# A change to a kernel

A Trainium2 kernel in raw Bass. Each change is traced through the code before it is run; then its result is given, and at the end why.

## The inputs

From the reference program:

~~~python
D_MODEL = 1024
BATCH = 1
SEQ = 1024
DEPTH = 2
DEC_BATCH = 1
DEC_SEQ = 64
PAST_LEN = 256
CHUNK = 64
QBLOCK = 128
ROPE_THETA = 500000.0
EPS = 1e-6
HEAD_DIM = 64
ROT_DIM = HEAD_DIM // 4
A_HEADS = 8
A_KV_HEADS = 2
IDX_HEADS = 8
IDX_DIM = 32
IDX_ROT = IDX_DIM // 4
TOPK_MAX = 256
B_HEADS = 8
Q_RANK = 256
KV_RANK = 128
B_NOPE = 64
B_ROPE = 32
B_VDIM = 64
C_HEADS = 8
D_HEADS = 8
D_FF = 2816
CONV_W = 3
N_EVEN = (DEPTH + 1) // 2
N_ODD = DEPTH // 2
EVEN_SPLIT = [A_HEADS * HEAD_DIM, A_KV_HEADS * HEAD_DIM, A_KV_HEADS * HEAD_DIM,
              IDX_HEADS * IDX_DIM, IDX_DIM, IDX_HEADS, Q_RANK, KV_RANK, B_ROPE]
ODD_SPLIT = [C_HEADS * HEAD_DIM] * 3 + [C_HEADS] + [D_HEADS * HEAD_DIM] * 3
EVEN_IN = sum(EVEN_SPLIT)
ODD_IN = sum(ODD_SPLIT)
EVEN_MIX = A_HEADS * HEAD_DIM + B_HEADS * B_VDIM
ODD_MIX = (C_HEADS + D_HEADS) * HEAD_DIM
kernel_name = 'hybrid_dsa_mla_fox_stickbreak_convffn_step'
~~~

The reference program's inputs, by name, type and shape:

~~~text
x_prompt: float32 [1, 1024, 1024]
x_sample: float32 [1, 64, 1024]
cache_a_k: float32 [1, 1, 256, 2, 64]
cache_a_v: float32 [1, 1, 256, 2, 64]
cache_a_idx_k: float32 [1, 1, 256, 32]
cache_b_latent: float32 [1, 1, 256, 128]
cache_b_rope: float32 [1, 1, 256, 32]
cache_c_k: float32 [1, 1, 256, 8, 64]
cache_c_v: float32 [1, 1, 256, 8, 64]
cache_c_logf: float32 [1, 1, 256, 8]
cache_d_k: float32 [1, 1, 256, 8, 64]
cache_d_v: float32 [1, 1, 256, 8, 64]
state_ffn_conv: float32 [2, 1, 2, 2816]
g_mix: float32 [2, 1024]
g_ffn: float32 [2, 1024]
g_final: float32 [1024]
w_in_even: float32 [1, 1024, 1480]
g_b_q: float32 [1, 256]
g_b_kv: float32 [1, 128]
w_b_uq: float32 [1, 256, 768]
w_b_ukv: float32 [1, 128, 1024]
w_o_even: float32 [1, 1024, 1024]
w_in_odd: float32 [1, 1024, 3080]
b_forget: float32 [1, 8]
w_o_odd: float32 [1, 1024, 1024]
w_up: float32 [2, 1024, 5632]
w_conv: float32 [2, 3, 2816]
b_conv: float32 [2, 2816]
w_down: float32 [2, 2816, 1024]
~~~

## The kernel

This version passes the check below. Parts that the changes do not touch are left out, as marked.

~~~python
from contextlib import ExitStack
import concourse.bass as bass
from concourse import mybir
F32 = mybir.dt.float32
F32R = mybir.dt.float32r
BF16 = mybir.dt.bfloat16
ALU = mybir.AluOpType
ACT = mybir.ActivationFunctionType
AX_X = mybir.AxisListType.X
ds = bass.ds
P = 128
D = 1024
KD = D // P
SEQ, DEC, PAST = 1024, 64, 256
NT = SEQ // P
TOK = SEQ + DEC
KEYS = SEQ + PAST + DEC
OWN = SEQ + PAST
KT = NT + PAST // P + 1
EPS = 1e-6
HD = 64
# ... lines 22 to 30 left out
FROM = 1
class Phase:
# ... lines 33 to 39 left out
    def sb(self, name, shape, dt=F32):
        return self.ctx.enter_context(self.nc.sbuf_tensor(f"{self.name}_{name}", shape, dt))
    def ps(self, name, shape=(P, 512), dt=F32):
        return self.ctx.enter_context(self.nc.psum_tensor(f"{self.name}_{name}", list(shape), dt))
    def sem(self, name):
        s = self.ctx.enter_context(self.nc.semaphore(f"{self.name}_{name}"))
        self.sems.append(s)
        return s
    def block(self):
        def reset(eng, share):
            for s in self.sems[share::4]:
                eng.sem_clear(s)
                eng.sem_inc(s, FROM)
# ... lines 53 to 74 left out
def key_tile(t):
    return (P * (t + 1), 0) if t < NT else (PAST + DEC, SEQ)
# ... lines 77 to 92 left out
class Norm:
    def __init__(self, ph, nc, consts, x, g_dram, hn=None, hf=None):
        self.nc, self.x = nc, x
        self.ident = consts["ident"]
# ... lines 97 to 103 left out
        self.tp = [ph.ps("ht0"), ph.ps("ht1")]
# ... lines 105 to 116 left out
    def act_square(self, act, i, x_sem, x_val):
        act.wait_ge(x_sem, FROM + x_val)
        act.wait_ge(self.hn_ready, FROM + i)
        self.nc.scalar.activation(self.junk[:], self.x, ACT.Square, scale=D ** -0.5,
                                  accum_out=self.stat[:, 0:1]).then_inc(self.ssq, 1)
    def act_root(self, act, i):
        act.wait_ge(self.ssq, FROM + i + 1)
        self.nc.scalar.activation(self.stat[:, 1:2], self.stat[:, 0:1], ACT.Sqrt, bias=self.eps[:]).then_inc(self.rt, 1)
    def dve_norm(self, dve, i):
        v = self.nc.vector
        dve.wait_ge(self.rt, FROM + i + 1)
        v.reciprocal(self.stat[:, 2:3], self.stat[:, 1:2]).then_inc(self.rinv, 1)
# ... lines 129 to 164 left out
def projection(nc, dram, consts, kind, x_src, g_dram, w_dram, dst, out):
    even, fox = kind == "even", kind == "c"
# ... lines 167 to 172 left out
    ident = consts["ident"]
    with Phase(nc, f"proj_{kind}") as ph:
        sb, sem = ph.sb, ph.sem
# ... lines 176 to 188 left out
        w_in = [sem(f"w_in{j}") for j in range(nl)]
# ... lines 190 to 222 left out
        def _(sp):
            def load_w(c):
# ... lines 225 to 227 left out
                sp.dma_start(landing[c % nl], w_dram[k * P:(k + 1) * P, w0:w0 + ww]).then_inc(w_in[c % nl], 16)
# ... lines 229 to 235 left out
            def store(i):
                n, pre, r0 = (DEC, "s", 0) if is_last(i) else (P, "p", i * P)
                def put(name, src):
                    sp.dma_start(rows(out[f"{pre}_{name}"], r0, n), src).then_inc(stored, 16)
# ... lines 240 to 255 left out
            for b in range(2):
# ... lines 257 to 264 left out
                else:
                    sp.dma_start(rows4[:, b].rearrange("p a n -> p (a n)"),
                                 dram[f"cache_{kind}_k"][0, 0, r].rearrange("t g d -> t (g d)")).then_inc(cache_in, 16)
                    sp.dma_start(dst["v"][:, NT + b, :],
                                 dram[f"cache_{kind}_v"][0, 0, r].rearrange("t g d -> t (g d)")).then_inc(cache_in, 16)
# ... lines 270 to 289 left out
        def _(act):
            s = nc.scalar
            s.preload_act_table_set("sqrt_and_others")
            def split_w(c):
                k, w0 = c // nw, (c % nw) * ww
                act.wait_ge(w_in[c % nl], FROM + 16 * (c // nl + 1))
                s.activation(whi[:, k, w0:w0 + ww], landing[c % nl], ACT.Copy).then_inc(w_hi, 1)
            def cache():
                for b in range(2):
                    act.wait_ge(cache_tp, FROM + b + 1)
                    c0 = SEQ + b * P
                    if even:
# ... lines 302 to 304 left out
                        s.activation(dst["krT"][64:96, c0:c0 + P], mm[b][64:96, 3 * P:4 * P], ACT.Copy).then_inc(cache_cp, 1)
# ... lines 306 to 315 left out
            def feature_major(i):
                n, q, kk, _ = span(i)
                act.wait_ge(tq_ready, FROM + ntq * i + 1)
                s.activation(dst["qaT" if even else "qT"][:, :, q], tq[0][:].rearrange("p (c t) -> p c t", c=4)[:, :, 0:n],
                             ACT.Copy, scale=HD ** -0.5).then_inc(tq_act, 1)
# ... lines 321 to 334 left out
            def up_query_T(i):
                for g in range(2):
# ... lines 337 to 339 left out
                    s.activation(qbT[:, 4 * g:4 * g + 4, :], tq[g][0:96, :].rearrange("p (h t) -> p h t", h=4),
                                 ACT.Copy, scale=96 ** -0.5).then_inc(qbT_ready, 1)
# ... lines 342 to 351 left out
            for i, slot in steps(act):
# ... lines 353 to 370 left out
                if even:
                    act.wait_ge(dve_step, FROM + i)
                    s.activation(norm.junk[:, 0:QR], proj[:, 1064:1320], ACT.Square, scale=QR ** -0.5,
                                 accum_out=nst[:, 0:1]).then_inc(sq_done, 1)
                    s.activation(norm.junk[:, QR:QR + KVR], proj[:, 1320:1448], ACT.Square, scale=KVR ** -0.5,
                                 accum_out=nst[:, 1:2]).then_inc(sq_done, 1)
                    act.wait_ge(sq_done, FROM + 2 * i + 2)
                    s.activation(nst[:, 2:4], nst[:, 0:2], ACT.Sqrt, bias=norm.eps[:]).then_inc(rt_done, 1)
# ... lines 379 to 387 left out
        def rope(v, dve, i, src, tab, nh, hd, off, half, cnt):
# ... lines 389 to 399 left out
            v.tensor_tensor(x2, r[2], r[3], ALU.add).then_inc(dve_rope, 1)
# ... lines 401 to 403 left out
        def _(dve):
# ... lines 405 to 421 left out
            def latents(i):
                dve.wait_ge(rt_done, FROM + i + 1)
                v.reciprocal(nst[:, 4:6], nst[:, 2:4]).then_inc(rr_done, 1)
# ... lines 425 to 480 left out
        def _(pe):
# ... lines 482 to 492 left out
            def transposes(i):
# ... lines 494 to 510 left out
                t.transpose(tq[1][0:96, 3 * P:4 * P], stage[:, P:P + 96], ident[:]).then_inc(tq_ready, 1)
# ... lines 512 to 534 left out
            for b in range(2):
# ... lines 536 to 540 left out
                else:
                    for c in range(4):
                        last = t.transpose(mm[b][:, c * P:(c + 1) * P], rows4[:, b, c, :], ident[:])
# ... lines 544 to 564 left out
                up_query(NT)
                up_query_T(NT)
TILES = NT + 1
def queries(t):
    return DEC if t == NT else P
def blocks(t, g):
    w = key_tile(t)[0]
    return [(b, min(P, w - b * P)) for b in range(4 * g, min(4 * g + 4, (w + P - 1) // P))]
TOPK_TILES = [(t, NT + 1 - t) for t in range(2, NT // 2 + 1)]
EARLY = [16, 8, 4]
TOPK_TURN = [(TOPK_P // 8 - e) // 4 for e in EARLY]
TURN = sorted((j / n, c) for c, n in enumerate(TOPK_TURN) for j in range(n))
class TopRounds:
    def __init__(self, ph, nc, work):
        self.nc, self.work = nc, work
        self.best = ph.sb("best", [P, 2, 8])
        self.found, self.gone = ph.sem("top_found"), ph.sem("top_gone")
    def round(self, dve, m, pair):
        v = self.nc.vector
        for i, t in enumerate(pair):
            if m or i:
                dve.wait_ge(self.gone, FROM + 2 * m + i - 1)
            v.max(self.best[:, i, :], self.work[t][:]).then_inc(self.found, 1)
        for i, t in enumerate(pair):
            dve.wait_ge(self.found, FROM + 2 * m + i + 1)
            v.match_replace(self.work[t][:], self.best[:, i, :], self.work[t][:], GONE).then_inc(self.gone, 1)
PAIRS = 4
ALL = [(p, t) for p in range(PAIRS) for t in range(TILES)]
EXPAND = {1: [0, 1], 2: [2], 3: [3], 4: [4], 5: [5], 6: [6], 7: [7], 8: [8]}
# ... lines 594 to 601 stand in the diff
        self.copied_by, self.place = [], []
# ... lines 603 to 609 stand in the diff
                here = [("x", 0, j) for j in range(9)] + here
            seq = []
            for what in here:
                by = copier(*what)
                counts[by] += 1
                self.copied_by.append(by)
                self.place.append(counts[by])
                seq.append((len(self.place) - 1, what))
                if what[0] == "x":
                    self.jobs[what[1:]] = len(self.place) - 1
            self.of.append(seq)
    def transposed(self, i):
        return max(j for j, what in self.of[i] if what[0] == "t") + 1
    def copied(self, i, by):
        return max((self.place[j] for j, what in self.of[i] if what[0] == "t" and self.copied_by[j] == by), default=0)
def attention(nc, dram, consts, kind, src):
    ident, ident_bf = consts["ident"], consts["ident_bf"]
    stick, mla, fox, dsa = kind == "d", kind == "b", kind == "c", kind == "a"
    mask = None if dsa else consts[{"b": "mask_chunk", "c": "mask_causal", "d": "mask_strict"}[kind]]
    n_units = len(ALL)
    def copier(what, x, j):
        if what == "x":
# ... lines 632 to 639 stand in the diff
    with Phase(nc, f"att_{kind}") as ph:
        sb, sem = ph.sb, ph.sem
        if mla:
            q = [sb(f"q{s}", [96, 2, TOK]) for s in range(2)]
            k = [[sb(f"k{s}{h}", [96, KEYS]) for h in range(2)] for s in range(2)]
# ... lines 645 to 660 stand in the diff
        exp_done = [sem(f"exp_done{h}") for h in range(2)]
# ... lines 662 to 668 stand in the diff
            q_in = [sem(f"q_in{s}") for s in range(2)]
        if stick:
            rest_done = [sem(f"rest_done{h}") for h in range(2)]
# ... lines 672 to 681 stand in the diff
            if dsa:
                return src["kaT"][h * HD:(h + 1) * HD, c0:c1]
            return src["kT"][h * HD:(h + 1) * HD, p, c0:c1]
        def asked(p, h, t, n):
            c = slice(t * P, t * P + n)
            if mla:
                return q[p % 2][:, h, c]
            return src["qaT" if dsa else "qT"][h * HD:(h + 1) * HD, p, c]
        def values(p, h, b, r):
            if mla:
                return v[p % 2][0:r, b, h * HD:(h + 1) * HD]
            if dsa:
                return src["v"][0:r, b, h * HD:(h + 1) * HD]
            return src["v"][0:r, b, p * P + h * HD:p * P + (h + 1) * HD]
        @block.sync
        def _(eng):
            def load_w(p):
                eng.dma_start(wkv[p % 2][:], dram["w_b_ukv"][0, :, p * 2 * P:(p + 1) * 2 * P]).then_inc(w_in[p % 2], 16)
            def load_q(p):
                eng.dma_start(q[p % 2][:], dram["qbT"][2 * p:2 * p + 2].rearrange("h d t -> d h t")).then_inc(q_in[p % 2], 16)
            def store(i):
                p, t = ALL[i]
                s, n = i % 2, queries(t)
                eng.wait_ge(o_out, FROM + i + 1)
                c = slice(t * P, t * P + n)
                if dsa:
                    for h in range(2):
                        f0 = h * 4 * HD + p * HD
                        eng.dma_start(out_T[f0:f0 + HD, c], oT[s][h * HD:(h + 1) * HD, 0:n]).then_inc(oT_stored[s], 16)
                else:
                    f0 = (0 if fox else 8 * HD) + p * P
                    eng.dma_start(out_T[f0:f0 + P, c], oT[s][:, 0:n]).then_inc(oT_stored[s], 16)
            if mla:
                for p in range(2):
                    load_w(p)
                    load_q(p)
            for i, (p, t) in enumerate(ALL):
                if mla and t == 0 and 0 < p < PAIRS - 1:
                    eng.wait_ge(tp_ready, FROM + groups.jobs[p, 8] + 1)
                    load_w(p + 1)
                    for h in range(2):
                        eng.wait_ge(s_ready[h], FROM + i)
                    load_q(p + 1)
                store(i)
            per = 2 if dsa else 1
            for s in range(2):
                eng.wait_ge(oT_stored[s], FROM + 16 * per * (n_units // 2))
# ... lines 729 to 740 stand in the diff
                        g.memset(left[s][h][:, SEQ:SEQ + 1], 1.0).then_inc(cleared, 1)
                pool.wait_ge(cleared, FROM + 4)
# ... lines 743 to 794 stand in the diff
                    h, c = j // 3, j % 3
                    return tt.matmul(o[0:HD, 0:448], wkv[p % 2][:, h * P:h * P + HD],
                                     src["latT"][:, c * 448:(c + 1) * 448], start=True, stop=True)
                for b in range(4 * (j - 6), min(4 * (j - 5), KT)):
                    r = DEC if b == KT - 1 else P
# ... lines 800 to 828 stand in the diff
                if mla and t == 0:
                    for j in range(6, 9):
                        x = groups.jobs[p, j]
                        pe.wait_ge(copied[groups.copied_by[x]], FROM + groups.place[x])
# ... lines 833 to 860 stand in the diff
                if j < 6:
                    last = copy(k[a % 2][j // 3][0:HD, (j % 3) * 448:(j % 3 + 1) * 448], tp[0:HD, 0:448])
                else:
                    b0 = 4 * (j - 6)
                    b1 = min(b0 + 4, KT - 1)
                    last = copy(v[a % 2][:, b0:b1, :].rearrange("p b d -> p (b d)"), tp[:, 0:(b1 - b0) * P])
                    if j == 8:
                        last = copy(v[a % 2][0:DEC, KT - 1, :], tp[0:DEC, (b1 - b0) * P:(b1 - b0 + 1) * P])
            else:
                t, s = ALL[i][1], i % 2
                n, bl = queries(t), blocks(t, j)
                if i >= 2:
                    eng.wait_ge(pv_done, FROM + i - 1)
                full = [b for b, r in bl if r == P]
                ends = [(full[0], full[-1] + 1, P)] if full else []
                ends += [(b, b + 1, r) for b, r in bl if r != P]
                for b0, b1, r in ends:
# ... lines 878 to 983 stand in the diff
                    b0 = src["bias_at"][t]
                    v_.tensor_scalar(src["bias"][:, b0:b0 + w.shape[1]], w[:], -3.2e38, NEG, ALU.is_gt, ALU.mult)
def index_scores(nc, dram, consts, src):
    with Phase(nc, "index") as ph:
        sb, sem = ph.sb, ph.sem
        work = [src["work"][t] if t in src["work"] else sb(f"work{t}", [P, key_tile(t)[0]]) for t in range(TILES)]
        relu = [sb(f"relu{s}", [P, SEQ]) for s in range(2)]
        best = sb("sample_best", [P, 8])
        qz = [sb(f"qz{s}", [P, 2, 4, P]) for s in range(2)]
        zeroed, q_ready = sem("zeroed"), sem("q_ready")
        tops = TopRounds(ph, nc, src["work"])
        order = [t for pair in TOPK_TILES for t in pair[::-1]] + [1, 0, NT]
        S = [ph.ps(f"s{s}", (P, SEQ)) for s in range(2)]
        s_ready, relu_done, acc_done, step, passed = sem("s_ready"), sem("relu_done"), sem("acc_done"), sem("step"), sem("passed")
        block = ph.block()
        H = 8
        qiT, kiT, wi, bias, at = src["qiT"], src["kiT"], src["wi"], src["bias"], src["bias_at"]
        @block.tensor
        def _(pe):
            for i, t in enumerate(order):
                w, k0 = key_tile(t)
                n = queries(t)
                for h in range(H):
                    u = i * H + h
                    if u >= 2:
                        pe.wait_ge(relu_done, FROM + u - 1)
                    if h == 0:
                        pe.wait_ge(q_ready, FROM + i + 1)
                    for c0 in range(0, w, 512):
                        cw = min(512, w - c0)
                        last = nc.tensor.matmul(S[u % 2][0:n, c0:c0 + cw], qz[i % 2][:, h // 4, h % 4, 0:n],
                                                kiT[:, k0 + c0:k0 + c0 + cw], start=True, stop=True)
                    last.then_inc(s_ready, 1)
# ... lines 1017 to 1023 left out
        def _(act):
            def spread(i):
                t = order[i]
                n = queries(t)
                if i >= 2:
                    act.wait_ge(s_ready, FROM + (i - 1) * H)
                for r in range(4):
                    hp = slice(32 * r, 32 * r + 32)
                    last = nc.scalar.activation(qz[i % 2][hp, :, r, 0:n], qiT[hp, :, t * P:t * P + n], ACT.Copy)
# ... lines 1033 to 1035 left out
            for i, t in enumerate(order):
# ... lines 1037 to 1039 left out
                for h in range(H):
                    u = i * H + h
                    act.wait_ge(s_ready, FROM + u + 1)
                    if u >= 2:
                        act.wait_ge(acc_done, FROM + u - 1)
                    nc.scalar.activation(relu[u % 2][0:n, 0:w], S[u % 2][0:n, 0:w], ACT.Relu).then_inc(relu_done, 1)
        @block.vector
        def _(dve):
# ... lines 1048 to 1051 left out
            for i, t in enumerate(order):
                w, n = key_tile(t)[0], queries(t)
                wk = work[t][0:n, :]
                for h in range(H):
# ... lines 1056 to 1060 left out
                    else:
                        dve.wait_ge(acc_done, FROM + u)
                        v.scalar_tensor_tensor(wk, r, f, wk, ALU.mult, ALU.add).then_inc(acc_done, 1)
# ... lines 1064 to 1069 left out
                if t < NT:
                    v.memset(work[t][0:P // 2, w - P // 2:w], -3.0e38).then_inc(step, 1)
# ... lines 1072 to 1087 left out
GROUPS = 3 * 32 + 8
def group(g):
    return slice(32 * g, 32 * g + 8)
def forget(nc, dram, consts, fc, dst, out):
    with Phase(nc, "forget") as ph:
        sb, sem = ph.sb, ph.sem
# ... lines 1094 to 1100 left out
        fk, fq = sb("fk", [GROUPS, KEYS], F32R), sb("fq", [GROUPS, TILES * P], F32R)
        place = sb("place", [GROUPS, 4, P], F32R)
        tp = [ph.ps(f"tp{b}") for b in range(4)]
        b_in, c_in, dstep, astep, tp_ready, tp_out, stored = (sem("b_in"), sem("c_in"), sem("dstep"), sem("astep"),
                                                              sem("tp_ready"), sem("tp_out"), sem("stored"))
        zeroed, placed = sem("zeroed"), sem("placed")
        spread, moved = sem("spread"), {"act": sem("moved_act"), "dve": sem("moved_dve")}
        pieces = [(what, p, c0, min(512, whole - c0)) for p in range(4)
                  for what, whole in (("fk", KEYS), ("fq", TILES * P)) for c0 in range(0, whole, 512)]
        rows_of = {"fk": fk, "fq": fq}
        def move(eng, by, j, copy):
            what, p, c0, n = pieces[j]
            eng.wait_ge(spread, FROM + j + 1)
            copy(dst[what][:, p, c0:c0 + n], tp[j % 4][:, 0:n]).then_inc(moved[by], 1)
        ident = consts["ident"]
        block = ph.block()
        @block.sync
        def _(sp):
            sp.dma_start(bf[:], dram["b_forget"][0:1, :].to_broadcast([P, 8])).then_inc(b_in, 16)
            sp.wait_ge(dstep, FROM + 5)
            for b in range(2):
                for g in range(4):
                    sp.dma_start(lf[:, NT + b, group(g)], dram["cache_c_logf"][0, 0, b * P:(b + 1) * P]).then_inc(c_in, 16)
# ... lines 1124 to 1127 left out
        def _(pool):
            g = nc.gpsimd
            g.memset(place[:].bitcast(F32), 0.0).then_inc(zeroed, 1)
            g.memset(fk[:].bitcast(F32), 0.0).then_inc(zeroed, 1)
            g.memset(fq[:].bitcast(F32), 0.0).then_inc(zeroed, 1)
        @block.vector
        def _(dve):
# ... lines 1135 to 1137 left out
            v.tensor_tensor(u[:], fc[:], bf[:].unsqueeze(1).to_broadcast([P, KT, 8]), ALU.add).then_inc(dstep, 1)
# ... lines 1139 to 1149 left out
            for c0, c1 in ((0, SEQ), (SEQ, KEYS)):
                a = lfT[:, c0:c1]
                v.tensor_tensor_scan(cum[:, c0:c1], a, a, 0.0, ALU.add, ALU.bypass).then_inc(dstep, 1)
# ... lines 1153 to 1156 left out
            for p in range(4):
                for h in range(2):
                    v.tensor_copy(place[:, p, h * HD:h * HD + 4],
                                  ident[0:GROUPS, :].rearrange("k (g r) -> k g r", g=4)[:, :, 2 * p + h]).then_inc(placed, 1)
# ... lines 1161 to 1172 left out
        def _(act):
# ... lines 1174 to 1178 left out
            s.activation(e[:], e[:], ACT.Exp, scale=-1.0).then_inc(astep, 1)
            act.wait_ge(astep, FROM + 2)
            s.activation(e[:], e[:], ACT.Ln, bias=1.0).then_inc(astep, 1)
            for b in range(3):
                act.wait_ge(tp_ready, FROM + b + 1)
                c0, c1 = b * 512, min(b * 512 + 512, KEYS)
                s.activation(lfT[:, c0:c1], tp[b][0:GROUPS, 0:c1 - c0], ACT.Copy).then_inc(tp_out, 1)
# ... lines 1186 to 1188 left out
        def _(pe):
            pe.wait_ge(c_in, FROM + 128)
            for b in range(3):
# ... lines 1192 to 1194 left out
                last.then_inc(tp_ready, 1)
# ... lines 1196 to 1198 left out
            for j, (what, p, c0, n) in enumerate(pieces):
                if j >= 4:
                    pe.wait_ge(moved["dve" if j % 2 else "act"], FROM + (j - 4) // 2 + 1)
                nc.tensor.matmul(tp[j % 4][:, 0:n], place[:, p, :], rows_of[what][:, c0:c0 + n], start=True, stop=True).then_inc(spread, 1)
def output_projection(nc, dram, consts, layer, w_dram, x_src, xres, hT):
    with Phase(nc, f"out_{layer}") as ph:
        sb, sem = ph.sb, ph.sem
# ... lines 1206 to 1215 left out
        w_in = [sem("w_in0"), sem("w_in1")]
# ... lines 1217 to 1222 left out
        def _(sp):
            def load_w(k):
                if k >= 2:
                    sp.wait_ge(w_lo, FROM + k - 1)
                sp.dma_start(wraw[:, k % 2, :], w_dram[k * P:(k + 1) * P, :]).then_inc(w_in[k % 2], 16)
# ... lines 1228 to 1256 left out
        def _(act):
            s = nc.scalar
            s.preload_act_table_set("sqrt_and_others")
            def split_w(k):
                act.wait_ge(w_in[k % 2], FROM + 16 * (k // 2 + 1))
# ... lines 1262 to 1288 left out
        def _(dve):
# ... lines 1290 to 1297 left out
            def add(i):
                dve.wait_ge(x_in, FROM + 16 * i + 16)
                for g in range(2):
                    dve.wait_ge(mm_ready, FROM + 2 * i + g + 1)
                    c = slice(g * 512, (g + 1) * 512)
                    v.tensor_tensor(x[:, c], mm[g][:], x[:, c], ALU.add).then_inc(added, 1)
# ... lines 1304 to 1348 left out
def conv_ffn(nc, dram, consts, layer, xres, hT, out, x_next):
    wup, wdn = dram["w_up"][layer], dram["w_down"][layer]
    last_layer = x_next is None
    with Phase(nc, f"ffn_{layer}") as ph:
        sb, sem = ph.sb, ph.sem
# ... lines 1354 to 1375 left out
        c0_done, c1_done, c2_done, silu_done, a_done, ahi_done, alo_done = (
            sem("c0"), sem("c1"), sem("c2"), sem("silu"), sem("a_done"), sem("ahi_done"), sem("alo_done"))
# ... lines 1378 to 1448 left out
        def _(act):
# ... lines 1450 to 1457 left out
            def chunk(i, c):
                for b in range(3):
# ... lines 1460 to 1471 left out
                    for g0, t0, w in gcols(b):
                        j = t0 - TB[b][0]
                        last = s.activation(cv[:, 0, j:j + w], G[:, g0 - 2:g0 - 2 + w], ACT.Identity,
                                            scale=ctap[:, c, 0:1], bias=ctap[:, c, 3:4])
# ... lines 1476 to 1495 left out
            if last_layer:
                for t in range(TILES):
                    n = queries(t)
                    act.wait_ge(dn_added, FROM + whole + 2 * t + 2)
                    s.activation(junk[0:n, :], xres[0:n, t, :], ACT.Square, scale=D ** -0.5,
                                 accum_out=stat[0:n, 0, t:t + 1]).then_inc(ssq, 1)
                    act.wait_ge(ssq, FROM + t + 1)
                    s.activation(stat[0:n, 1, t:t + 1], stat[0:n, 0, t:t + 1], ACT.Sqrt,
                                 bias=consts["eps"][0:n]).then_inc(rt, 1)
        @block.vector
        def _(dve):
            v = nc.vector
            def final(t):
                n = queries(t)
                dve.wait_ge(rt, FROM + t + 1)
                v.reciprocal(stat[0:n, 2, t:t + 1], stat[0:n, 1, t:t + 1]).then_inc(rinv, 1)
# ... lines 1512 to 1550 left out
            v.memset(ahi[:, :, TOK:].bitcast(F32), 0.0).then_inc(started, 1)
# ... lines 1552 to 1587 left out
                nc.tensor.transpose(dn[b][:, 0:n], rowbuf[0:n, b * P:(b + 1) * P], consts["ident"][0:n, 0:n]).then_inc(tap_tp, 1)
# ... lines 1589 to 1613 left out
            nc.tensor.transpose(up[0][0:4 * NF, 0:P], tail[:].rearrange("p j c -> p (j c)"), consts["ident"][:]).then_inc(tail_tp, 1)
def hybrid_step(nc, dram, out):
    with ExitStack() as ctx:
        def sb(name, shape, dt=F32):
            return ctx.enter_context(nc.sbuf_tensor(name, shape, dt))
        ident, ident_bf = sb("ident", [P, P]), sb("ident_bf", [P, P], BF16)
# ... lines 1620 to 1639 left out
        with ExitStack() as even:
            def esb(name, shape, dt=F32):
                return even.enter_context(nc.sbuf_tensor(name, shape, dt))
            widths = [key_tile(t)[0] for t in range(TILES)]
            src = {"qaT": esb("qaT", [P, 4, TOK]), "kaT": esb("kaT", [P, KEYS]), "v": esb("va", [P, KT, P]),
# ... lines 1645 to 1648 left out
            src["bias"] = esb("bias", [P, sum(widths)], BF16)
# ... lines 1650 to 1659 left out
        for kind, c0, w in (("c", 0, C_IN), ("d", C_IN, D_IN)):
            with ExitStack() as odd:
                def osb(name, shape, dt=F32):
                    return odd.enter_context(nc.sbuf_tensor(f"{kind}_{name}", shape, dt))
                src = {"qT": osb("qT", [P, 4, TILES * P]), "kT": osb("kT", [P, 4, KEYS]), "v": osb("v", [P, KT, 512])}
# ... lines 1665 to 1668 left out
                    src.update(fq=osb("fq", [P, 4, TILES * P], F32R), fk=osb("fk", [P, 4, KEYS], F32R))
# ... lines 1670 to 1687 left out
def _constants():
# ... lines 1689 to 1692 left out
    for n_rot in (16, 8, 32):
        half = n_rot // 2
# ... lines 1695 to 1699 left out
    hidden = [np.eye(P), (i[:, None] < P // 2) & (i[None, :] >= P // 2), i[None, :] > i[:, None], i[None, :] >= i[:, None]]
# ... lines 1701 to 1718 left out
~~~

## The check

Each version is built for the chip and then run in the instruction-level simulator with its race detector on. The run must end, and the outputs must be finite and agree with the reference within bounds. A version can fail by a data race, a semaphore race, a deadlock, NaN or inf, wrong values, a read of memory that it has not written, or a refusal by the build. The simulator fills memory that was never written with NaN and refuses most reads of bytes that still belong to an earlier tile. The race detector takes semaphore waits and drains, with what follows from them, as order. Queue order serves between TensorE's matmuls and transposes, except in the row-tile case below; on another engine it does not order a compute instruction's write after an earlier compute instruction's read, whatever the distance. It also counts as data races, when nothing orders them, two engines on one PSUM bank and 32-partition quadrant, reads included; two matmuls from different row tiles of one tiling mode into one bank and quadrant; and two Pool instructions in which different Q7 cores both read or both write the same 16 partitions, the cores being counted from each operand's start partition. A wait on an engine's compute instruction covers its earlier compute instructions. Most reads of SBUF or PSUM bytes last written under another tensor's name are refused, padding included.

## Change 1, to the kernel above

~~~diff
--- before.py
+++ after.py
@@ -594,8 +594,18 @@
 def halves(i):
     w = key_tile(ALL[i][1])[0]
     return [0, 1] if w > 512 else [i % 2]
-def before_in_bank(i):
-    return max((j for j in range(i) if set(halves(j)) & set(halves(i))), default=None)
+def chunks(i):
+    w = key_tile(ALL[i][1])[0]
+    return [(0, 0, 512), (1, 512, w - 512)] if w > 512 else [(i % 2, 0, w)]
+def chunks_until(i):
+    return sum(len(chunks(j)) for j in range(i + 1))
+def before_in_bank(i, half):
+    for j in range(i - 1, -1, -1):
+        for c, (x, _, _) in enumerate(chunks(j)):
+            if x == half:
+                return j, chunks_until(j - 1) + c + 1
+    return None
+TPB = 3
 class Groups:
     def __init__(self, copier, expands):
         self.of = []
@@ -603,7 +613,7 @@
         counts = {"act": 0, "dve": 0}
         self.jobs = {}
         for i, (p, t) in enumerate(ALL):
-            here = [("t", h, g) for h in range(2) for g in range(2) if blocks(t, g)]
+            here = [("t", h, g) for g in range(2) for h in range(2) if blocks(t, g)]
             if expands and p + 1 < PAIRS:
                 here += [("x", p + 1, j) for j in EXPAND.get(t, [])]
             if expands and i == 0:
@@ -632,8 +642,6 @@
             return "dve" if j % 2 else "act"
         if mla:
             return "act"
-        if stick:
-            return "act" if x == 0 else "dve"
         return "act" if x == 0 else "dve"
     groups = Groups(copier, mla)
     out_T = dram["att"].rearrange("t d -> (t d)").rearrange("(d t) -> d t", t=TOK)
@@ -645,16 +653,20 @@
             v = [sb(f"v{s}", [P, KT, P]) for s in range(2)]
             wkv = [sb(f"wkv{s}", [P, 2 * P]) for s in range(2)]
             tops = TopRounds(ph, nc, src["work"])
-        prob = [[sb(f"prob{s}{h}", [P, SEQ]) for h in range(2)] for s in range(3)]
+        ahead = 3 if stick else 2
+        ring = ahead + 1
+        prob = [[sb(f"prob{s}{h}", [P, SEQ]) for h in range(2)] for s in range(ring)]
+        if mla or fox:
+            hidden = sb("hidden", [P, SEQ], BF16)
         if stick:
-            rest = [sb(f"rest{h}", [P, SEQ]) for h in range(2)]
+            rest = [[sb(f"rest{s}{h}", [P, SEQ]) for h in range(2)] for s in range(2)]
             left = [[sb(f"left{s}{h}", [P, SEQ + 1]) for h in range(2)] for s in range(2)]
         pt = [[sb(f"pt{s}{h}", [P, 8, P]) for h in range(2)] for s in range(2)]
         oT = [sb(f"oT{s}", [P, P]) for s in range(2)]
-        nm, rs, rr = sb("nm", [P, 6]), sb("rs", [P, 6]), sb("rr", [P, 6])
+        nm, rs, rr = (sb(x, [P, 2 * ring]) for x in ("nm", "rs", "rr"))
         S = [ph.ps(f"s{h}", (P, SEQ)) for h in range(2)]
-        TP = [ph.ps(f"tp{g}") for g in range(2)]
-        O = [ph.ps(f"o{g}") for g in range(2)]
+        TP = [ph.ps(f"tp{g}") for g in range(TPB)]
+        O = ph.ps("o")
         cleared, staged = sem("cleared"), sem("staged")
         s_ready = [sem(f"s_ready{h}") for h in range(2)]
         max_done = [sem(f"max_done{h}") for h in range(2)]
@@ -662,7 +674,8 @@
         prob_ready = [sem(f"prob_ready{h}") for h in range(2)]
         tp_ready = sem("tp_ready")
         copied = {"act": sem("copied_act"), "dve": sem("copied_dve")}
-        pv_done, rcp_done, o_out = sem("pv_done"), sem("rcp_done"), sem("o_out")
+        rcp_done = [sem(f"rcp_done{h}") for h in range(2)]
+        pv_done, o_out = sem("pv_done"), sem("o_out")
         oT_stored = [sem(f"oT_stored{s}") for s in range(2)]
         if mla:
             w_in = [sem(f"w_in{s}") for s in range(2)]
@@ -672,10 +685,16 @@
             taken_done = [sem(f"taken_done{h}") for h in range(2)]
             scan_done = [sem(f"scan_done{h}") for h in range(2)]
         block = ph.block()
-        read_by = max_done if dsa else taken_done if stick else exp_done
-        def scores_of(i, h, n, w):
-            c0 = 512 * halves(i)[0]
-            return S[h][0:n, c0:c0 + w]
+        def scores_of(i, h, n, c=None):
+            half, c0, cw = chunks(i)[c or 0]
+            w = key_tile(ALL[i][1])[0] if c is None else cw
+            return S[h][0:n, 512 * half:512 * half + w]
+        def hidden_of(t, n, w):
+            if dsa:
+                b0 = src["bias_at"][t]
+                return src["bias"][0:n, b0:b0 + w]
+            b0 = 0 if mla and t == NT else SEQ - P - (w - n)
+            return hidden[0:n, b0:b0 + w]
         def keys(p, h, c0, c1):
             if mla:
                 return k[p % 2][h][:, c0:c1]
@@ -729,12 +748,16 @@
         @block.gpsimd
         def _(pool):
             g = nc.gpsimd
+            if mla or fox:
+                g.memset(hidden[:, 0:SEQ - P], 0.0).then_inc(cleared, 1)
+                g.tensor_copy(hidden[:, SEQ - P:], mask[:]).then_inc(cleared, 1)
             if mla:
+                pool.wait_ge(cleared, FROM + 2)
                 for s in range(2):
                     for h in range(2):
                         g.tensor_copy(k[s][h][64:96, :], src["krT"][64:96, :]).then_inc(staged, 1)
             if fox:
-                g.memset(src["qT"][:, :, TOK:], 0.0).then_inc(cleared, 1)
+                g.memset(src["qT"][:, :, TOK:], 0.0).then_inc(staged, 1)
             if stick:
                 for s in range(2):
                     for h in range(2):
@@ -743,52 +766,50 @@
             for i, (p, t) in enumerate(ALL):
                 n, w = queries(t), key_tile(t)[0]
                 for h in range(2):
-                    pr = prob[i % 3][h][0:n, 0:w]
+                    pr = prob[i % ring][h][0:n, 0:w]
                     if stick:
                         pool.wait_ge(scan_done[h], FROM + i + 1)
-                        pool.wait_ge(taken_done[h], FROM + i + 1)
+                        pool.wait_ge(taken_done[h], FROM + chunks_until(i))
                         g.tensor_tensor(pr, pr, left[i % 2][h][0:n, SEQ - w + 1:SEQ + 1], ALU.mult).then_inc(prob_ready[h], 1)
                     else:
-                        c = 2 * (i % 3) + h
-                        pool.wait_ge(rcp_done, FROM + i + 1)
+                        c = 2 * (i % ring) + h
+                        pool.wait_ge(rcp_done[h], FROM + i + 1)
                         g.tensor_scalar(pr, pr, rr[0:n, c:c + 1], 1.0, ALU.mult, ALU.mult).then_inc(prob_ready[h], 1)
         @block.tensor
         def _(pe):
             tt = nc.tensor
-            def scores(i):
+            def scores(i, c):
                 p, t = ALL[i]
-                w, k0 = key_tile(t)
+                k0 = key_tile(t)[1]
                 n = P if fox else queries(t)
-                j = before_in_bank(i)
-                if j is not None:
+                half, c0, cw = chunks(i)[c]
+                before = before_in_bank(i, half)
+                if before is not None:
                     for h in range(2):
-                        pe.wait_ge(read_by[h], FROM + j + 1)
+                        if stick:
+                            pe.wait_ge(taken_done[h], FROM + before[1])
+                        else:
+                            pe.wait_ge(max_done[h], FROM + before[0] + 1)
                 if mla and t == 0:
                     pe.wait_ge(q_in[p % 2], FROM + 16 * (p // 2 + 1))
                     for j in range(6):
                         x = groups.jobs[p, j]
                         pe.wait_ge(copied[groups.copied_by[x]], FROM + groups.place[x])
-                masked = None if dsa or (mla and t == NT) else queries(t)
-                last = [None, None]
-                for c0 in range(0, w, 512):
-                    cw = min(512, w - c0)
-                    final = c0 + cw == w
+                masked = queries(t) if stick and c + 1 == len(chunks(i)) else None
+                for h in range(2):
+                    last = tt.matmul(scores_of(i, h, n, c), asked(p, h, t, n), keys(p, h, k0 + c0, k0 + c0 + cw),
+                                     start=True, stop=not fox and not masked)
+                    if not fox and not masked:
+                        last.then_inc(s_ready[h], 1)
+                if fox:
                     for h in range(2):
-                        o = scores_of(i, h, n, w)
-                        last[h] = tt.matmul(o[:, c0:c0 + cw], asked(p, h, t, n), keys(p, h, k0 + c0, k0 + c0 + cw),
-                                            start=True, stop=not fox and not (final and masked))
-                    if fox:
-                        for h in range(2):
-                            o = scores_of(i, h, n, w)
-                            hp = slice(h * HD, (h + 1) * HD)
-                            last[h] = tt.matmul(o[:, c0:c0 + cw], src["fq"][hp, p, t * P:t * P + n],
-                                                src["fk"][hp, p, k0 + c0:k0 + c0 + cw], start=False, stop=not final)
-                    if final and masked:
-                        for h in range(2):
-                            o = scores_of(i, h, n, w)
-                            last[h] = tt.matmul(o[:, w - masked:w], ident_bf[:, 0:n], mask[:, 0:masked], start=False, stop=True)
-                for h in range(2):
-                    last[h].then_inc(s_ready[h], 1)
+                        hp = slice(h * HD, (h + 1) * HD)
+                        tt.matmul(scores_of(i, h, n, c), src["fq"][hp, p, t * P:t * P + n],
+                                  src["fk"][hp, p, k0 + c0:k0 + c0 + cw], start=False, stop=True).then_inc(s_ready[h], 1)
+                if masked:
+                    for h in range(2):
+                        tt.matmul(scores_of(i, h, n, c)[:, cw - masked:cw], ident_bf[:, 0:n], mask[:, 0:masked],
+                                  start=False, stop=True).then_inc(s_ready[h], 1)
             def expand(p, j, o):
                 wv = wkv[p % 2][:].rearrange("p (h x) -> p h x", h=2)[:, :, HD:P]
                 if j < 6:
@@ -800,29 +821,34 @@
                     last = tt.matmul(o[0:r, (b % 4) * P:(b % 4 + 1) * P],
                                      src["latT"][:, b * P:b * P + r], wv, start=True, stop=True)
                 return last
-            def pieces(i, kinds):
-                p, t = ALL[i]
-                n = queries(t)
+            def piece(i, x, what, a, j):
+                n = queries(ALL[i][1])
+                tp = TP[x % TPB]
+                if x >= TPB:
+                    pe.wait_ge(copied[groups.copied_by[x - TPB]], FROM + groups.place[x - TPB])
+                if what == "x":
+                    if j == 0:
+                        pe.wait_ge(w_in[a % 2], FROM + 16 * (a // 2 + 1))
+                    last = expand(a, j, tp)
+                else:
+                    pe.wait_ge(prob_ready[a], FROM + i + 1)
+                    for b, r in blocks(ALL[i][1], j):
+                        last = tt.transpose(tp[0:r, (b % 4) * P:(b % 4) * P + n],
+                                            prob[i % ring][a][0:n, b * P:b * P + r], ident[0:n, 0:n])
+                last.then_inc(tp_ready, 1)
+            def transposed(i, group):
                 for x, (what, a, j) in groups.of[i]:
-                    if what not in kinds:
-                        continue
-                    if x >= 2:
-                        pe.wait_ge(copied[groups.copied_by[x - 2]], FROM + groups.place[x - 2])
+                    if what == "t" and j == group:
+                        piece(i, x, what, a, j)
+            def expanded(i):
+                for x, (what, a, j) in groups.of[i]:
                     if what == "x":
-                        if j == 0:
-                            pe.wait_ge(w_in[a % 2], FROM + 16 * (a // 2 + 1))
-                        last = expand(a, j, TP[x % 2])
-                    else:
-                        pe.wait_ge(prob_ready[a], FROM + i + 1)
-                        for b, r in blocks(t, j):
-                            last = tt.transpose(TP[x % 2][0:r, (b % 4) * P:(b % 4) * P + n],
-                                                prob[i % 3][a][0:n, b * P:b * P + r], ident[0:n, 0:n])
-                    last.then_inc(tp_ready, 1)
+                        piece(i, x, what, a, j)
             def products(i):
                 p, t = ALL[i]
                 n, s, w = queries(t), i % 2, key_tile(t)[0]
-                if i >= 2:
-                    pe.wait_ge(o_out, FROM + i - 1)
+                if i:
+                    pe.wait_ge(o_out, FROM + i)
                 for by in ("act", "dve"):
                     if groups.copied(i, by):
                         pe.wait_ge(copied[by], FROM + groups.copied(i, by))
@@ -833,28 +859,31 @@
                 for g in range(2):
                     for b, r in blocks(t, g):
                         for h in range(2):
-                            last = tt.matmul(O[s][h * HD:(h + 1) * HD, 0:n], values(p, h, b if t < NT else NT + b, r),
+                            last = tt.matmul(O[h * HD:(h + 1) * HD, 0:n], values(p, h, b if t < NT else NT + b, r),
                                              pt[s][h][0:r, b, 0:n], start=(b == 0), stop=(b * P + r == w))
                 last.then_inc(pv_done, 1)
             if mla:
                 pe.wait_ge(staged, FROM + 4)
-                pieces(0, "x")
+                expanded(0)
             if fox:
-                pe.wait_ge(cleared, FROM + 1)
-            scores(0)
-            scores(1)
+                pe.wait_ge(staged, FROM + 1)
+            for i in range(ahead):
+                for c in range(len(chunks(i))):
+                    scores(i, c)
             for i in range(n_units):
-                pieces(i, "tx" if i else "t")
-                if i + 2 < n_units:
-                    scores(i + 2)
+                for c in range(2):
+                    transposed(i, c)
+                    if i + ahead < n_units and c < len(chunks(i + ahead)):
+                        scores(i + ahead, c)
                 if i:
+                    expanded(i)
                     products(i - 1)
             products(n_units - 1)
         def copy_piece(eng, by, x, i, what, a, j):
             act = by == "act"
             copy = (lambda o, z: nc.scalar.activation(o, z, ACT.Copy)) if act else nc.vector.tensor_copy
             eng.wait_ge(tp_ready, FROM + x + 1)
-            tp = TP[x % 2]
+            tp = TP[x % TPB]
             if what == "x":
                 if a > 1:
                     eng.wait_ge(pv_done, FROM + (a - 1) * TILES)
@@ -878,106 +907,138 @@
                     z = tp[:].rearrange("p (b t) -> p b t", b=4)[0:r, b0 - 4 * j:b1 - 4 * j, 0:n]
                     last = copy(pt[s][a][0:r, b0:b1, 0:n], z)
             last.then_inc(copied[by], 1)
-        def pieces_of(eng, by, i, kind=None):
+        def pieces_of(eng, by, i, kind, group=None):
             for x, (what, a, j) in groups.of[i]:
-                if groups.copied_by[x] == by and kind in (None, what):
+                if groups.copied_by[x] == by and what == kind and group in (None, j):
                     copy_piece(eng, by, x, i, what, a, j)
         @block.scalar
         def _(act):
             s_ = nc.scalar
+            def sigmoids(i, c):
+                p, t = ALL[i]
+                n, c0, cw = queries(t), chunks(i)[c][1], chunks(i)[c][2]
+                for h in range(2):
+                    act.wait_ge(s_ready[h], FROM + chunks_until(i - 1) + c + 1)
+                    if i >= 2:
+                        act.wait_ge(scan_done[h], FROM + i - 1)
+                    s_.activation(rest[i % 2][h][0:n, c0:c0 + cw], scores_of(i, h, n, c), ACT.Sigmoid,
+                                  scale=-1.0).then_inc(rest_done[h], 1)
+                for h in range(2):
+                    if i >= ring:
+                        act.wait_ge(tp_ready, FROM + groups.transposed(i - ring))
+                    s_.activation(prob[i % ring][h][0:n, c0:c0 + cw], scores_of(i, h, n, c), ACT.Sigmoid).then_inc(taken_done[h], 1)
             def exponential(i, h):
                 p, t = ALL[i]
-                n, s, w = queries(t), i % 3, key_tile(t)[0]
-                if stick:
-                    act.wait_ge(s_ready[h], FROM + i + 1)
-                    if i:
-                        act.wait_ge(scan_done[h], FROM + i)
-                    z = scores_of(i, h, n, w)
-                    s_.activation(rest[h][0:n, 0:w], z, ACT.Sigmoid, scale=-1.0).then_inc(rest_done[h], 1)
-                    if i >= 3:
-                        act.wait_ge(tp_ready, FROM + groups.transposed(i - 3))
-                    s_.activation(prob[s][h][0:n, 0:w], z, ACT.Sigmoid).then_inc(taken_done[h], 1)
-                    return
+                n, s, w = queries(t), i % ring, key_tile(t)[0]
                 act.wait_ge(max_done[h], FROM + i + 1)
-                if i >= 3:
-                    act.wait_ge(tp_ready, FROM + groups.transposed(i - 3))
-                    act.wait_ge(rcp_done, FROM + i - 2)
+                if i >= ring:
+                    act.wait_ge(rcp_done[h], FROM + i - ring + 1)
                 c = slice(2 * s + h, 2 * s + h + 1)
-                z = prob[s][h][0:n, 0:w] if dsa else scores_of(i, h, n, w)
-                s_.activation(prob[s][h][0:n, 0:w], z, ACT.Exp, bias=nm[0:n, c], scale=-1.0 if dsa else 1.0,
-                              accum_out=rs[0:n, c]).then_inc(exp_done[h], 1)
+                z = prob[s][h][0:n, 0:w]
+                s_.activation(z, z, ACT.Exp, bias=nm[0:n, c], scale=-1.0, accum_out=rs[0:n, c]).then_inc(exp_done[h], 1)
+            if stick:
+                for i in range(ahead):
+                    for c in range(len(chunks(i))):
+                        sigmoids(i, c)
+                for i in range(n_units):
+                    for c in range(2):
+                        pieces_of(act, "act", i, "t", c)
+                        if i + ahead < n_units and c < len(chunks(i + ahead)):
+                            sigmoids(i + ahead, c)
+                return
             if mla:
                 pieces_of(act, "act", 0, "x")
-            for i in range(2):
-                for h in range(2):
-                    exponential(i, h)
+            for h in range(2):
+                exponential(0, h)
+            exponential(1, 0)
             for i in range(n_units):
-                pieces_of(act, "act", i, None if i else "t")
+                pieces_of(act, "act", i, "t", 0)
+                if i + 1 < n_units:
+                    exponential(i + 1, 1)
+                pieces_of(act, "act", i, "t", 1)
                 if i + 2 < n_units:
-                    for h in range(2):
-                        exponential(i + 2, h)
+                    exponential(i + 2, 0)
+                if i:
+                    pieces_of(act, "act", i, "x")
         @block.vector
         def _(dve):
             v_ = nc.vector
             def top(i, h):
                 p, t = ALL[i]
-                n, s, w = queries(t), i % 3, key_tile(t)[0]
-                dve.wait_ge(s_ready[h], FROM + i + 1)
+                n, s, w = queries(t), i % ring, key_tile(t)[0]
+                if i == 0 and not dsa:
+                    dve.wait_ge(cleared, FROM + 2)
+                dve.wait_ge(s_ready[h], FROM + chunks_until(i))
                 c = slice(2 * s + h, 2 * s + h + 1)
-                if i >= 3:
-                    dve.wait_ge(exp_done[h], FROM + i - 2)
-                if dsa:
-                    if i >= 3:
-                        dve.wait_ge(tp_ready, FROM + groups.transposed(i - 3))
-                    b0 = src["bias_at"][t]
-                    v_.tensor_tensor_reduce(prob[s][h][0:n, 0:w], scores_of(i, h, n, w), src["bias"][0:n, b0:b0 + w], -1.0,
-                                            3.0e38, ALU.add, ALU.min, nm[0:n, c]).then_inc(max_done[h], 1)
-                else:
-                    v_.tensor_reduce(nm[0:n, c], scores_of(i, h, n, w), AX_X, ALU.max, negate=True).then_inc(max_done[h], 1)
-            def over_sum(i):
-                n, s = queries(ALL[i][1]), i % 3
-                for h in range(2):
-                    dve.wait_ge(exp_done[h], FROM + i + 1)
-                    if i >= 3:
-                        dve.wait_ge(prob_ready[h], FROM + i - 2)
-                v_.reciprocal(rr[0:n, 2 * s:2 * s + 2], rs[0:n, 2 * s:2 * s + 2]).then_inc(rcp_done, 1)
+                if i >= ring:
+                    dve.wait_ge(exp_done[h], FROM + i - ring + 1)
+                    dve.wait_ge(tp_ready, FROM + groups.transposed(i - ring))
+                v_.tensor_tensor_reduce(prob[s][h][0:n, 0:w], scores_of(i, h, n), hidden_of(t, n, w), -1.0, 3.0e38,
+                                        ALU.add, ALU.min, nm[0:n, c]).then_inc(max_done[h], 1)
+            def over_sum(i, h):
+                n, s = queries(ALL[i][1]), i % ring
+                dve.wait_ge(exp_done[h], FROM + i + 1)
+                if i >= ring:
+                    dve.wait_ge(prob_ready[h], FROM + i - ring + 1)
+                c = slice(2 * s + h, 2 * s + h + 1)
+                v_.reciprocal(rr[0:n, c], rs[0:n, c]).then_inc(rcp_done[h], 1)
             def scan(i, h):
                 p, t = ALL[i]
                 n, w = queries(t), key_tile(t)[0]
-                dve.wait_ge(rest_done[h], FROM + i + 1)
+                dve.wait_ge(rest_done[h], FROM + chunks_until(i))
                 if i >= 2:
                     dve.wait_ge(prob_ready[h], FROM + i - 1)
-                r = rest[h][0:n, 0:w][:, ::-1]
+                r = rest[i % 2][h][0:n, 0:w][:, ::-1]
                 v_.tensor_tensor_scan(left[i % 2][h][0:n, SEQ - w:SEQ][:, ::-1], r, r, 1.0, ALU.mult, ALU.bypass).then_inc(scan_done[h], 1)
             def output(i):
                 n, s = queries(ALL[i][1]), i % 2
                 dve.wait_ge(pv_done, FROM + i + 1)
                 if i >= 2:
                     dve.wait_ge(oT_stored[s], FROM + 16 * (2 if dsa else 1) * (i // 2))
-                v_.tensor_copy(oT[s][:, 0:n], O[s][:, 0:n]).then_inc(o_out, 1)
+                v_.tensor_copy(oT[s][:, 0:n], O[:, 0:n]).then_inc(o_out, 1)
+            if stick:
+                for i in range(ahead):
+                    scan(i, 0)
+                    if i + 1 < ahead:
+                        scan(i, 1)
+                for i in range(n_units):
+                    pieces_of(dve, "dve", i, "t", 0)
+                    if i + ahead - 1 < n_units:
+                        scan(i + ahead - 1, 1)
+                    pieces_of(dve, "dve", i, "t", 1)
+                    if i + ahead < n_units:
+                        scan(i + ahead, 0)
+                    if i:
+                        output(i - 1)
+                output(n_units - 1)
+                return
             if mla:
                 pieces_of(dve, "dve", 0, "x")
             for i in range(2):
                 for h in range(2):
-                    scan(i, h) if stick else top(i, h)
-            if not stick:
-                over_sum(0)
+                    top(i, h)
+            for h in range(2):
+                over_sum(0, h)
+            over_sum(1, 0)
             rounds = 0
             for i, (p, t) in enumerate(ALL):
-                if i >= 2:
-                    output(i - 2)
-                pieces_of(dve, "dve", i, None if i else "t")
-                if not stick and i + 1 < n_units:
-                    over_sum(i + 1)
+                for c in range(2):
+                    pieces_of(dve, "dve", i, "t", c)
+                if i + 1 < n_units:
+                    over_sum(i + 1, 1)
                 if i + 2 < n_units:
                     for h in range(2):
-                        scan(i + 2, h) if stick else top(i + 2, h)
+                        top(i + 2, h)
+                if i:
+                    pieces_of(dve, "dve", i, "x")
+                    output(i - 1)
+                if i + 2 < n_units:
+                    over_sum(i + 2, 0)
                 if mla:
                     for j in range(len(TURN) * t // TILES, len(TURN) * (t + 1) // TILES):
                         tops.round(dve, rounds, TOPK_TILES[TURN[j][1]])
                         rounds += 1
-            for i in (n_units - 2, n_units - 1):
-                output(i)
+            output(n_units - 1)
             if mla:
                 dve.wait_ge(tops.gone, FROM + 2 * rounds)
                 for t, w in src["work"].items():
~~~

### Trace

1. Hunks in order.
- `chunks`, `chunks_until`, `before_in_bank(i, half)`, `TPB = 3`: scores are counted in bank-sized chunks.
- `Groups`: transposes are ordered by group, then head.
- `copier`: a redundant stick branch is removed.
- Buffers: `ring = ahead + 1` (stick 4, others 3), `hidden` bf16, `rest` doubled, `TP` three banks, `O` one bank, `rcp_done` per head.
- `scores_of`, `hidden_of`: new index arithmetic.
- Pool: fills `hidden` under `cleared`; fox's memset moves to `staged`.
- PE: `scores(i, c)`, `piece`, `transposed`, `expanded`, a new `products` wait.
- `copy_piece`, `pieces_of`: `x % TPB` and a group filter.
- Scalar: chunked sigmoids; exp in place on `prob`.
- Vector: masked `tensor_tensor_reduce` for all softmax kinds, per-head `over_sum`, new orders for scan and output.

2. PSUM. `S` is 2 × 1024 fp32 = 4 banks, `TP` 3, `O` 1. That is exactly the 8 banks of 2 KiB that the Trainium skill's PSUM page gives.

3. SBUF. Stick grows most: `prob` 24576 to 32768 and `rest` 8192 to 16384. With `qT` 18432, `kT` 21504, `v` 22528, `left` 16400, `pt` 16384, `oT` 1024 and statistics 96, it reaches 145520. Old fox held the first three (62464), `fq`+`fk` 39936, `fc` 352, `prob` 24576, `pt` 16384, `oT` 1024 and statistics 72: 144808. New fox adds 2048: 146856. The peak of the odd pair thus rises by about 2 KiB; mla also rises by 2 KiB. The resident total is in left-out lines, so no overflow is shown.

4. Chunk arithmetic. t=4 has w=640: chunks (0,0,512), (1,512,128). t=3 at i=3 has (1,0,512). t=8 has w=320 in half i%2. `scores_of(i,h,n)` with c None spans 512·half to +w, at most 1024, since w>512 implies half 0. `chunks_until`: units 0–3 give 1–4, unit 4 gives 6, unit 8 gives 13. PE increments `s_ready[h]` exactly once per chunk per head in each branch: the plain matmul, fox's second matmul, or stick's mask matmul. The counts agree.

5. Does every `s_ready` reader count chunks? `top` waits `chunks_until(i)`; sigmoids wait `chunks_until(i - 1) + c + 1`. The sync queue still has `eng.wait_ge(s_ready[h], FROM + i)` before `load_q(p + 1)`. At p=1, i=9, nine chunks are reached at scores(6,0), while units 7 and 8 must still read `q[0]`, so this wait alone is too weak. The preceding wait is `tp_ready >= FROM + groups.jobs[p, 8] + 1`. Job (1,8) belongs to unit 8, and PE issues it in `expanded(8)`, after scores(8), (9) and (10). A wait on that matmul covers the earlier ones. `store(8)`, which sync issues earlier, also waits `o_out`, which follows products(8). For p=2 the job is in unit 17 and the same holds. Closed by the `tp_ready` wait.

6. Reuse of S. Stick scores(4,1) uses half 1; the last user is unit 3 chunk 0, so it waits `taken_done` of 4. Scalar reads S for `rest` before it reads S for `prob`, so the taken count covers both reads. For the others scores wait `max_done` of that unit; exp no longer reads S, only `z = prob[...]`. A sigmoid on chunk 0 beside PE on chunk 1 touches different banks. Closed.

7. Mask by `hidden`. For t=4, n=128, w=640: b0 = 896−512 = 384, ending at 1024, so the mask falls on the last 128 columns. Fox t=8: b0 = 896−256 = 640, ending at 960, which takes mask columns 0–63. mla t=8 reads 0:320, all zero. The reduce writes −(S+mask), with minimum = −max; exp takes scale −1 and bias nm, giving exp(S+mask−max). dsa already uses these operands: one PSUM input, one bf16 SBUF input and an fp32 SBUF output, all starting at partition 0. `dve.wait_ge(cleared, FROM + 2)` covers both fills.

8. Pool cores. `hidden` starts at partition 0, so core 4 writes 64–79; `k[s][h][64:96]` starts at 64, so core 0 writes those. The inserted `pool.wait_ge(cleared, FROM + 2)` separates them. The later pool multiply follows `rcp_done`, hence exp, top, scores and PE's `staged` wait of 4. Fox's one `staged` increment meets PE's wait of 1. Stick's `cleared` still receives four increments only. Closed.

9. Softmax buffers, ring 3. top(3) writes prob slot 0 after `tp_ready >= transposed(0)` and nm after `exp_done` of 1. exp(3) overwrites rs after `rcp_done[h]` of 1; its prob access follows `max_done`. `over_sum(3,h)` writes rr after `prob_ready[h]` of 1. Coverage: prologue exps (0,0),(0,1),(1,0), then (i+1,1) and (i+2,0); `over_sum` has the same set. No pair is skipped or doubled.

10. Stick buffers. sigmoids(4) write `prob[0]` after the transposes of 0, and `rest[0]` after `scan_done[h]` of 3, that is, after scan(2). scan(i) writes `left[i%2]` after the pool's unit i−2. Pool waits `taken_done` of `chunks_until(i)`, so both chunks are present. Scans: prologue (0,·),(1,·),(2,0); step 0 gives (2,1) and (3,0); step 33 gives (35,1). All are covered.

11. Transpose ring. PE issues g0h0, g0h1, g1h0, g1h1, then x, which is the index order. Copies filter by group in that order, so `place` matches on both engines. g1h1 at x+3 waits for the scalar copy of g0h0, which precedes any sigmoid or exp of that step. mla unit 0: x jobs 0–8 in the prologue, then transposes 9 and 10 wait for copies 6 and 7. Closed.

12. Deadlock in stick, step 1. PE: T(1,0), scores(4,0) on taken 3, scores(4,1) on taken 4 (scalar step 0), products(0). Scalar sigmoids(4) need scan(2,1), issued at vector step 0. Vector scan(4,0) needs six rest counts, reached after scores(4,1); output(0) follows products(0). In general sigmoids(i+3) at step i need scan(i+1,1) from step i−1. No cycle appears.

13. Deadlock in softmax, step i. T(i) needs `over_sum(i,0)` from step i−2 and (i,1) from i−1. scores(i+2,0) need at most top(i+1), from i−1. Scalar exp(i+1,1) needs the same top. Vector copies both groups before top(i+2), and PE reaches T(i,1) without needing top(i+2). exp(i+2,0) follows top(i+2), and `over_sum(i+2,0)` comes last. Apart from job 0's wait on `w_in`, `expanded(i)` waits only on copies already issued; its own copies follow it. Pair 2's job 0 at unit 10 needs load_w(2), issued after store(8), whose output is at vector step 9. No cycle.

14. One `O` bank. products(i) waits `o_out` of i, so output(i−1) has finished reading. output(i−1) at step i follows products(i−1) at step i, and products(i) comes at step i+1. Head outputs are partitions 0–63 and 64–127, so their start flags clear different quadrants. `pt[s]` is rewritten after `pv_done` of i−1. The last unit is handled by both final calls.

15. The riskiest access is the `load_q` overwrite behind the now weak `s_ready` count; the `tp_ready` wait on job (p,8) closes it. Residual risk is the resident SBUF total and left-out constant definitions. The forecast is a pass.

Verdict before the run: it passes the check (chance of passing: 88 in 100).

### Result

The version passed the check. It also gave the right result on a Trainium2 chip.

## Why change 1 passed

A near version failed with a data race:

~~~text
RaceCondition: Serialization hazard (Pool instruction with Q7 core 0 writing SBUF partitions 64-79 then Pool instruction with Q7 core 4 writing SBUF partitions 64-79): the earlier instruction is Pool instruction #10 and engine Pool is only synchronized with Pool instructions through #6 when the current instruction issues; two Q7 cores both reading, or both writing, the same 16 SBUF partitions at the same time can corrupt data and hang the Pool engine (seen on trn2 hardware). Make the Pool engine wait for the earlier instruction's completion before it issues the current one.
Earlier instruction:
[cut]
~~~

From that version to this one:

~~~diff
--- before.py
+++ after.py
@@ -749,5 +749,9 @@
         def _(pool):
             g = nc.gpsimd
+            if mla or fox:
+                g.memset(hidden[:, 0:SEQ - P], 0.0).then_inc(cleared, 1)
+                g.tensor_copy(hidden[:, SEQ - P:], mask[:]).then_inc(cleared, 1)
             if mla:
+                pool.wait_ge(cleared, FROM + 2)
                 for s in range(2):
                     for h in range(2):
@@ -755,7 +759,4 @@
             if fox:
                 g.memset(src["qT"][:, :, TOK:], 0.0).then_inc(staged, 1)
-            if mla or fox:
-                g.memset(hidden[:, 0:SEQ - P], 0.0).then_inc(cleared, 1)
-                g.tensor_copy(hidden[:, SEQ - P:], mask[:]).then_inc(cleared, 1)
             if stick:
                 for s in range(2):
~~~

The place most easily broken is the start of the Pool queue in the mla kind. `g.memset(hidden[:, 0:SEQ - P], 0.0)` and the `g.tensor_copy` that follows start at partition 0, so Q7 core 4 serves 64–79. `g.tensor_copy(k[s][h][64:96, :], src["krT"][64:96, :])` starts at 64, so core 0 serves them.

The message states the rule: two cores both writing the same 16 partitions need a completion wait between them. The Trainium skill's GPSIMD page adds that consecutive Pool instructions are not a barrier between cores. `pool.wait_ge(cleared, FROM + 2)` supplies the wait here.

The near version put both `hidden` writes after the `k` copies, with no wait. Its message reports core 0, then core 4, on 64–79. The printed part names no tensor. The lines that differ only move the `hidden` writes and add the wait, and of the Pool instructions in the attention code only the `k` copies start at partition 64, so the pair is a `k` copy and then a `hidden` write.

The later move back to partition 0, the multiply on `pr`, is ordered by `rcp_done[h]`: through exp, `max_done` and the scores it reaches PE's `pe.wait_ge(staged, FROM + 4)`. In fox every Pool operand here starts at partition 0, so the cores agree. The near version was stopped by the checker; its chip run is not shown, but the hazard is real on trn2.

The trace in hindsight. The forecast was right. Step 8 decided it: it derived core 4 and core 0 on 64–79, quoted the inserted wait, and followed `staged` to the first `pr` multiply. The recount agrees on 145520 and 146856 bytes, 13 chunks through unit 8, and eight PSUM banks. Step 5's weak `s_ready` count is real and harmless: the `tp_ready` wait on job (1,8) follows all scores of pair 0. Steps 3 and 15 left the resident SBUF total open because its lines are left out; the successful build settles it.

To carry over. When a change adds Pool instructions beside others whose operands start at a different partition, map each to its Q7 cores and look for a completion wait or a drain between every pair in which different cores both read or both write the same 16 partitions, in the issue order as written.
